# Two gated attention branches over 512 tokens, merged and projected

A Trainium2 kernel in Tile, and a series of changes to it. Each change is traced through the code, then its result is given.

The kernel projects 512 tokens of width 1024 into two attention branches, gates and merges their results, and multiplies by `w_out`, whose product is split into seven quadrant products. Several generators (`attention`, `gemms`, `cmp`, `x_rms`, `x_again`) are interleaved while the program is built; they issue the matmuls and transposes, and `Chain` objects issue the ScalarE, VectorE and GpSimd steps. Weights stream from HBM through `Stream`, which splits each tile of at most 512 columns into an `F32R` high part and a remainder, and `mm3` adds three products of these parts in PSUM. Buffers come from tagged pools with fixed slot counts, such as 45 for `att` and eight PSUM banks under tags `g`, `s`, `t` and `o`. Data dependences between tiles order the engines, while `room` and `release` hold back a claim until the earlier owner's last reader has been issued, and `ready` holds back a generator until a chain's steps have been issued.

## The inputs

The reference program's inputs, by name, type and shape:

~~~text
x: float32 [1, 512, 1024]
norm_w: float32 [1, 1024]
w_in: float32 [1, 1024, 5912]
q_norm_a: float32 [1, 64]
k_norm_a: float32 [1, 64]
q_norm_b: float32 [1, 64]
k_norm_cmp: float32 [1, 64]
k_norm_sel: float32 [1, 64]
k_norm_win: float32 [1, 64]
cmp_pos_k: float32 [1, 32, 64]
cmp_w1_k: float32 [1, 2048, 256]
cmp_w2_k: float32 [1, 256, 64]
cmp_pos_v: float32 [1, 32, 64]
cmp_w1_v: float32 [1, 2048, 256]
cmp_w2_v: float32 [1, 256, 64]
rel_bias: float32 [32, 16]
w_branch_a: float32 [1, 512, 1024]
w_branch_b: float32 [1, 512, 1024]
w_out: float32 [1, 1024, 1024]
~~~

## The kernel

This version passes the check below. Parts that the changes do not touch are left out, as marked.

~~~python
import heapq
import itertools
from collections import deque
from contextlib import ExitStack
import numpy as np
import concourse.bass as bass
import concourse.tile as tile
from concourse import mybir
from concourse._compat import with_exitstack
F32 = mybir.dt.float32
F32R = mybir.dt.float32r
AF = mybir.ActivationFunctionType
ALU = mybir.AluOpType
AX = mybir.AxisListType
S = 512
D = 1024
DH = 64
P = 128
NT = S // P
KT = D // P
NEG = -1e30
EPS = 1e-6
TW = 640
NG = 16
C32 = 32
CMPH = 256
COFF, NCST = {}, 0
# ... lines 28 to 30 left out
POFF = [0, 128, 384, 768]
WT = 512
NW = 8
AHEAD = 6
SLACK = 3e3
XSLACK = 4e3
BANKS = dict(a="g", b="g", c="gt")
YB = {"g3": (0, 1), 6: (2, 3)}
YA = {"g1": (0, 1), "g2": (2, 3)}
SEQ = ("z0", "g0", "z1", "g1", "g2", 0, 4, 1, "g3", 5, 2, 6, 3, 7)
ASUM = 62e3
ASTEP = 12e3
XPREP = (22e3, 12e3)
XSTEP = 3e3
XA = 0
LEAD = 17e3
RAWS = (6, 45)
NRAW, NATT = RAWS
LAND = 1000
SLOW = dict(D=1.01, A=1.01, P=1.05)
POWC = 180
CMARGIN = 1000
UNITS = 4
W1B = 2
SCRATCH = 2048
NWARM = 31
LAT = 60
SHARE_A = 1.1
SHARE_N = 0.7
SHARE_F = 1.1
SHARE_C = 1.0
LAG = 40000
XR = 6000.0
MARGIN = 600
XQ = 1200
QA, KA_, VA, ZA, QB, KC, VC, KSL, VSL, KWN, VWN, GB, ZB, GM = (
# ... lines 67 to 87 left out
def hybrid_kernel(ctx: ExitStack, tc: tile.TileContext, x, x0, xT, wtok, wchan, wz, wgate, gains, w1,
                  relone, wbr, wout, consts, out):
    nc = tc.nc
    cp = ctx.enter_context(tc.tile_pool(name="cp", bufs=1))
    wp = ctx.enter_context(tc.tile_pool(name="wp", bufs=NW))
    pg = ctx.enter_context(tc.tile_pool(name="pg", bufs=2, space=bass.MemoryType.PSUM))
    pss = ctx.enter_context(tc.tile_pool(name="pss", bufs=2, space=bass.MemoryType.PSUM))
    pst = ctx.enter_context(tc.tile_pool(name="pst", bufs=3, space=bass.MemoryType.PSUM))
    pso = ctx.enter_context(tc.tile_pool(name="pso", bufs=1, space=bass.MemoryType.PSUM))
    drp = ctx.enter_context(tc.tile_pool(name="drp", bufs=1, space=bass.MemoryType.DRAM))
    ET = mybir.EngineType
    ctx.enter_context(tc.manual_schedule(engines={ET.PE, ET.DVE, ET.Activation, ET.Pool, ET.SP}))
    uid = [0]
    def nm(s):
        uid[0] += 1
        return f"{s}{uid[0]}"
# ... lines 104 to 106 left out
    OUT = {"A": 105, "D": 85, "P": 30}
    done, marked = {}, {}
    ap_ = ctx.enter_context(tc.tile_pool(name="att", bufs=NATT))
    sp = ctx.enter_context(tc.tile_pool(name="sp", bufs=2))
    RES = {"g": (pg, 2), "s": (pss, 2), "t": (pst, 3), "o": (pso, 1), "sb": (sp, 3), "gmt": (sp, 3), "nraw": (sp, 2),
# ... lines 112 to 115 left out
    ENG = {"A": nc.scalar, "D": nc.vector, "d": nc.vector, "P": nc.gpsimd, "p": nc.gpsimd}
    lock = {"d": 0.0, "P": 0.0}
    def ca(n):
        return 93 + 0.834 * n
    def cap(n):
        return 51 + 0.834 * n
    def cd(n):
        return 65 + 1.045 * n
    def cg(n):
        return 180 + 2.08 * n
    def cm(n):
        return 4.5 + 0.4427 * n
    def either(n):
        return {"d": cd(n), "P": cg(n)}
    def ends(k, t, n):
# ... lines 131 to 135 left out
    class Chain:
        def __init__(c, t=None, held=False, slack=0.0):
            c.slack = slack
            c.t = now[0] if t is None else t
# ... lines 140 to 147 left out
        def do(c, cost, fn, frees=None, slot=None):
            c.q.append((cost, fn, frees, slot))
            if len(c.q) == 1 and not c.held:
                c.push()
            return c
        def mark(c, *names):
            def f():
                for n in names:
                    done[n] = c.t
                    for fn in marked.pop(n, ()):
                        fn()
            return c.do(None, f)
        @staticmethod
        def after_mark(name, fn):
            if name in done:
                fn()
            else:
                marked.setdefault(name, []).append(fn)
        def call(c, fn):
            return c.do(None, fn)
        def step(c):
# ... lines 169 to 180 left out
            else:
                if now[0] > 30e3:
                    cost = {k: n * SLOW[k.upper()] for k, n in cost.items()}
                end, k = min((ends(k, c.t, n), k) for k, n in cost.items())
                wait = free[k.upper()] - 40 - c.t
                if wait > 0 and c.slack > 0:
                    c.slack -= wait
# ... lines 188 to 198 left out
            if c.q:
                c.push()
        def ready(c):
            return None if c.q or c.held else c.t
    busy = []
    def dma(dst, src, n, t=None):
        nc.sync.dma_start(out=dst, in_=src)
        s, n = max(free["Q"], (now[0] if t is None else t) + 1000), max(450, n * P / 360)
        for a, b in busy:
            if a < s + n and b > s:
                n += min(n, b - s)
        free["Q"] = s + n
        return s + n + (LAND if now[0] > 30e3 else 1000)
# ... lines 212 to 215 left out
    def alloc(tag, name, shape=(P, 512), dt=F32):
        pool, n = RES[tag]
        t = pool.tile(list(shape), dt, name=nm(name), tag=tag, bufs=n)
        keep.append(t)
        h = held[tag]
        if len(h) >= n:
            h.remove(min((z for z in h if z[0] is not None), key=lambda z: z[0]))
        owner[id(t)] = o = [None, tag]
        h.append(o)
        return t
    def psum(tag, name, dt=F32):
        return alloc(tag, name, dt=dt)
    def release(t, when=None):
        o = owner[id(t)]
        o[0] = now[0] if when is None else when
        for c in waiters[o[1]]:
            c.t = max(c.t, o[0])
            c.push()
        waiters[o[1]].clear()
    def room(*tags):
        def f():
            r = 0.0
            for tag in tags:
                if len(held[tag]) >= RES[tag][1]:
                    t = [z[0] for z in held[tag] if z[0] is not None]
                    if not t:
                        return None
                    r = max(r, min(t))
            return r
        return f
    def need(*names):
        def f():
            t = [done.get(n) for n in names]
            return None if None in t else max(t)
        return f
    def all_of(*chains):
        def f():
            t = [c.ready() for c in chains]
            return None if None in t else max(t)
        return f
    W1_ = [None]
    class Stream:
# ... lines 258 to 260 left out
        def load(w, force=False):
            i = w.loaded
            if i < len(w.raws) and i - w.freed < (NRAW if force else w.bufs):
                src, n = w.raws[i]
                t = wp.tile([P, WT], F32, name=nm("wr"), tag="wraw", bufs=NRAW)[:, :n]
                w.raw[i] = t, dma(t, src, 4 * n)
                w.loaded += 1
        def used(w):
            w.freed += 1
            while w.loaded < len(w.raws) and w.loaded - w.freed < w.bufs:
                w.load()
        def split(w, upto):
            while len(w.chain) < min(upto, len(w.raws)):
                i = len(w.chain)
                if w.loaded <= i:
                    assert w.loaded - w.freed < NRAW
                    w.load(True)
                raw, t = w.raw[i]
                n = w.raws[i][1]
                hi, lo = w.mk_hi(i)[:, :n], w.mk_lo(i)[:, :n]
                w.out[i] = hi, lo
                c = w.chain[i] = Chain(max(now[0], t), slack=SLACK if w is not W1_[0] and now[0] > 30e3 else 0.0)
                def f(e, hi=hi, raw=raw):
                    if e is nc.scalar:
                        e.copy(hi, raw)
                    elif e is nc.vector:
                        e.tensor_copy(hi, raw)
                    else:
                        e.tensor_scalar(hi, raw, 1.0, 1.0, op0=ALU.mult, op1=ALU.mult)
                lead = i == 0 and w is not W1_[0]
                c.do({"D": cd(n)} if lead else {"A": ca(n), "P": 78 + n}, f).mark((w, 0, i))
                if lead:
                    c.call(lambda c=c: setattr(c, "t", max(c.t, 4600.0)))
                c.do({"D": cd(n)} if lead else either(n), lambda e, hi=hi, lo=lo, raw=raw: e.tensor_sub(lo, raw, hi.bitcast(F32))).mark((w, 1, i))
                c.call(w.used)
        def take(w, n, width):
            w.split(w.i + n)
            r = []
            for i in range(w.i, w.i + n):
                hi, lo = w.out.pop(i)
                r += [(hi[:, k:k + width], lo[:, k:k + width], w.chain[i])
                      for k in range(0, hi.shape[-1], width)]
            w.i += n
            return r
    def mm3(dst, sts, mvs, rows=1, start=True, stop=True, again=False):
        n = len(sts)
        cost = cm(dst.shape[-1]) * rows
        for k in range(0, n, rows):
            ks = range(k, k + rows)
            cs = {id(z[2]): z[2] for i in ks for z in (sts[i], mvs[i]) if z[2]}.values()
            if cs:
                yield all_of(*cs)
            for a, b in ((0, 0), (1, 0), (0, 1)):
                for i in ks:
                    nc.tensor.matmul(dst, sts[i][a], mvs[i][b], start=(start and i == a == b == 0),
                                     stop=(stop and i == n - 1 and b == 1), skip_group_check=again)
                if rows > 1 or b:
                    yield cost if rows > 1 else 3 * cost
    hh = cp.tile([P, KT, S], F32R, name="hh")
    hl = cp.tile([P, KT, S], F32R, name="hl")
    warm = cp.tile([P, 2], mybir.dt.bfloat16, name="warm")
    nc.gpsimd.memset(warm, 0.0)
    wcol = cp.tile([P, KT], F32, name="wcol")
    mhalf = cp.tile([P, 8], F32, name="mhalf")
    nc.gpsimd.memset(mhalf, -0.5)
    ones = cp.tile([P, 1], F32, name="ones")
    nc.gpsimd.memset(ones, 1.0)
    cst = cp.tile([P, NCST], F32, name="cst")
    gn = cp.tile([P, 6, DH], F32, name="gn")
    identr = cp.tile([P, P], F32R, name="identr")
    onesr = cp.tile([P, P], F32R, name="onesr")
    nc.vector.tensor_copy(onesr, ones.to_broadcast([P, P]))
    rx = cp.tile([P, NT], F32, name="rx")
    nrx = cp.tile([P, NT], F32, name="nrx")
    R = cp.tile([P, S], F32, name="R")
    w0 = wp.tile([P, WT], F32, name="wr0", tag="wraw", bufs=NRAW)
    nc.scalar.activation(R[:, :8], mhalf, AF.Exp)
    kcs = cp.tile([P, 2, 2, C32], F32R, name="kcs")
    gate = cp.tile([P, 24, NT], F32, name="gate")
# ... lines 340 to 348 left out
    w2t = cview("w2").rearrange("p (k a d) -> p k a d", k=2, a=2)
    def rsqrt_mean(c, dst, ss, n, w, parts=P):
        v = (lambda z: z() if callable(z) else z)
        c.do({"D": 70}, lambda e: e.tensor_scalar(v(ss), v(ss), 1.0 / n, EPS, op0=ALU.mult, op1=ALU.add))
        c.do({"p": 430 + POWC * w}, lambda e: e.tensor_tensor(v(dst), v(ss), mhalf[:parts, :w], op=ALU.pow))
    def att(name, dt=F32R):
        return ap_.tile([P, 512], dt, name=nm(name), tag="a")
# ... lines 356 to 366 left out
    pw = pg.tile([P, 512], F32, name="pw", tag="g")
# ... lines 368 to 389 left out
    def x_square(k):
        c, b = Chain(xat[k] + XQ), {}
        def f(e):
            b["t"] = alloc("gmt", "xsq") if k else sq_sum
            e.activation(b["t"], xts[k], AF.Square)
        def add():
            sums.do(None, lambda t=c.t: setattr(sums, "t", max(sums.t, t)))
            if k:
                sums.do(either(512), lambda e: e.tensor_add(sq_sum, sq_sum, b["t"]), lambda: b["t"])
            if k == KT - 1:
                sums.mark("sq")
# ... lines 401 to 421 left out
    def x_diag(c):
        c.call(lambda: setattr(c, "t", max(c.t, done["ident"])))
        c.do({"p": 160}, lambda e: e.tensor_scalar(nrx, rx, -1.0, 1.0, op0=ALU.mult, op1=ALU.mult))
        rh, rl = (cp.tile([P, NT], dt_, name=n_) for n_, dt_ in (("rxh", F32R), ("rxl", F32)))
# ... lines 426 to 450 left out
    ORDER_T = ("v", "qk0", "kc", "qk1", "vc", "kb", "qb", "vb", "za0", "za1", "za2", "za3")
# ... lines 452 to 454 left out
    wsum = {w: drp.tile([4, n_, P, 512], F32, name=nm("wsum")) for w, n_ in (("z", 2), (0, 4), (1, 4), (2, 4))}
    def quads(w):
        return wz if w == "z" else wgate[w] if w < 2 else wout
    def operand(p_, w, j):
        s_ = wsum[w]
        return {1: lambda: quads(w)[0, j], 2: lambda: quads(w)[1, j], 4: lambda: quads(w)[3, j], 5: lambda: s_[0, j], 6: lambda: s_[1, j],
                3: lambda: s_[2, j], 7: lambda: s_[3, j]}[p_]()
# ... lines 462 to 475 left out
    for q in SEQ:
        if q in range(8):
            tiles.append((wbr[q, 0], 512))
        else:
            tiles += [(operand(p_, "z" if q[0] == "z" else 0, int(q[1])), 512) for p_ in (1, 2, 6, 5, 7, 3, 4)]
    for j in range(4):
        for p_ in (1, 2):
            tiles.append((operand(p_, 1, j), 512))
        for p_ in (5, 6, 3, 7):
            tiles.append((operand(p_, 1, j), 512))
        tiles += [(wbr[j, 1], 512), (operand(4, 1, j), 512), (wbr[j + 4, 1], 512)]
    for p_ in (1, 2, 6, 5, 7, 3, 4):
        tiles += [(operand(p_, 2, k), 512) for k in range(4)]
    from_att = set()
    for n_ in ORDER_T:
        if n_ in tlay and tlay[n_][1] == KT:
            o_ = sum(len(tok_tiles(z)) if z in tlay else 2 for z in ORDER_T[:ORDER_T.index(n_)])
            from_att |= set(range(o_, o_ + KT, 2))
    W = Stream(tiles, NRAW - 1, lambda i: att("wh") if i in from_att else wp.tile([P, WT], F32R, name=nm("wh"), tag="whi"),
               lambda i: att("wl") if i in from_att else wp.tile([P, WT], F32R, name=nm("wl"), tag="wlo"))
    W1 = W1_[0] = Stream([(w1[kv, q], 512) for kv in range(2) for q in range(8)], 1, lambda i: att("vh"), lambda i: att("vl"))
    def ahead(f):
        W.split(W.i + min(4, int(f * 4 + 0.8)))
    def gemm_tok(name, emit, tags="gggg"):
        _, nt, n, kk = tlay[name]
        ws = []
        for t in range(NT):
            yield room(tags[t])
# ... lines 504 to 561 left out
    def val(z):
        return z() if callable(z) else z
    def split(ch, dst, src, frees=None):
        ch.do({"A": ca(256)}, lambda e: e.copy(dst[:, :, 0, :], val(src)))
        ch.do(either(256), lambda e: e.tensor_sub(dst[:, :, 1, :], val(src), dst[:, :, 0, :].bitcast(F32)), frees)
    def norm(ch, dst, ps, t, H, gi):
        b, n = {}, H * DH
        out = dst.bitcast(F32)[:, :n].rearrange("p (h d) -> p h d", d=DH)
        def f0(e):
            b["t"] = alloc("nraw", "nraw", (P, 8, DH))
            b["raw"] = b["t"][:, :H]
            b["ss"], b["r"] = (sp.tile([P, 8], F32, name=nm(z), tag=z, bufs=4)[:, :H] for z in ("nss", "nr"))
            e.activation(b["raw"], ps[:, :n].rearrange("p (h d) -> p h d", d=DH), AF.Copy, scale=rx[:, t:t + 1])
        ch.do({"A": 100 + cap(n)}, f0, ps, "nraw")
        ch.do({"A": ca(n)}, lambda e: e.activation(out, b["raw"], AF.Square))
        ch.do({"D": cd(n)}, lambda e: e.reduce_sum(b["ss"], out, axis=AX.X))
        rsqrt_mean(ch, lambda: b["r"], lambda: b["ss"], DH, H)
        ch.do(either(n), lambda e: e.tensor_mul(out, b["raw"], b["r"].unsqueeze(2).to_broadcast([P, H, DH])), lambda: b["t"])
        if gi == 1:
            z = out[:, 4:]
            ch.do(either(256), lambda e: e.tensor_mul(z, z, gn[:, 1, :].unsqueeze(1).to_broadcast([P, 4, DH])))
        elif gi:
            z = out.rearrange("p (a b) d -> p a b d", a=2)
            ch.do(either(256), lambda e: e.tensor_mul(z, z, gn[:, gi:gi + 2, :].unsqueeze(2).to_broadcast([P, 2, 2, DH])))
    def hl4(t):
        return t.rearrange("p (h s d) -> p h s d", s=2, d=DH)
    toks = {}
    def proj_norm(name, gi, tags="gggg"):
        toks[name] = [None] * NT
        def emit(t, ps):
            toks[name][t] = att(name, F32)
            ch = Chain(now[0] + 230)
            if name == "kb":
                e_ = sp.tile([P, 24], F32, name=nm("ge"), tag="ge", bufs=4)
                ch.do({"A": 164}, lambda e: e.activation(e_, ps[:, 256:280], AF.Exp, scale=nrx[:, t:t + 1]))
            norm(ch, toks[name][t], ps, t, 4 if name == "kb" else 8, gi)
            if name == "kb":
                def g1(e):
                    e.tensor_scalar_add(e_, e_, 1.0)
                    e.reciprocal(gate[:, :, t], e_)
                ch.do({"D": 300}, g1)
            ch.mark(f"{name}.{t}")
        yield from gemm_tok(name, emit, tags)
    vbs = [], []
    def proj_v(name, outs, first=False):
        for o in outs:
            toks[o] = [None] * NT
        def emit(t, ps):
            ch = Chain(now[0] + 230)
            for g in range(2 if name == "vb" else 0):
                if not t % 2:
                    vbs[g].append(att("vb"))
                dst = vbs[g][t // 2][:, t % 2 * 256:t % 2 * 256 + 256].rearrange("p (b s d) -> p b s d", s=2, d=DH)
                src, r = ps[:, :256].rearrange("p (b g d) -> p g b d", g=2, d=DH)[:, g], rx[:, t:t + 1]
                ch.do({"A": 252}, lambda e, dst=dst, src=src, r=r: e.activation(dst[:, :, 0, :], src, AF.Copy, scale=r))
                ch.do({"D": 200}, lambda e, dst=dst, src=src, r=r: e.scalar_tensor_tensor(
                    dst[:, :, 1, :], src, r, dst[:, :, 0, :].bitcast(F32), op0=ALU.mult, op1=ALU.subtract), ps if g else None)
            for i, o in enumerate(outs if name != "vb" else ()):
                toks[o][t] = att(o)
                dst, src, r = hl4(toks[o][t]), ps[:, 256 * i:256 * i + 256].rearrange("p (h d) -> p h d", d=DH), rx[:, t:t + 1]
                ch.do({"A": 358}, lambda e, dst=dst, src=src, r=r: e.activation(dst[:, :, 0, :], src, AF.Copy, scale=r))
                ch.do({"D": 396}, lambda e, dst=dst, src=src, r=r: e.scalar_tensor_tensor(
                    dst[:, :, 1, :], src, r, dst[:, :, 0, :].bitcast(F32), op0=ALU.mult, op1=ALU.subtract),
                    ps if i == len(outs) - 1 else None)
            ch.mark(*(f"{o}.{t}" for o in outs))
# ... lines 627 to 629 left out
    rtab = drp.tile([NG, 16, TW], F32, name="rtab")
# ... lines 631 to 642 left out
        def f():
            done["rtab"] = dma(rtab.rearrange("(two c) h v -> (c h) two v", two=2),
                               rt.unsqueeze(1).to_broadcast([P, 2, TW]), 5120)
            release(rt, now[0] + 2300)
        c.call(f)
    def load_bias(h):
        T = alloc("T", "T")
# ... lines 650 to 654 left out
    def compress_w(kv):
        st = xws[kv] = []
        b = {}
        def emit(ps):
            ch = Chain(now[0] + 230)
            for g in range(2):
                for l in range(2):
                    v = lambda z, g=g, l=l: z[g * 64:(g + 1) * 64, :].rearrange("p (j l) -> p l j", l=2)[:, l, :]
                    def f(e, g=g, l=l, v=v):
                        if not g and not l:
                            b["X"] = alloc("gmt", "X", (P, 2, 256))
                        e.tensor_mul(b["X"][64 * l:64 * l + 64, g, :], v(ps), v(R))
                    ch.do({"D": 335}, f, ps if g and l else None, None if g or l else "gmt")
            for i8 in range(2):
                XW = att("XW", F32).rearrange("p (i g c) -> p i g c", g=2, c=C32)
                ch.do({"p": 140}, lambda e, XW=XW: e.memset(XW[:, :, :, 31:32], 0.0))
                for g in range(2):
                    ch.do(either(248), lambda e, XW=XW, g=g, i8=i8: e.tensor_tensor(
                        XW[:, :, g, 0:31], b["X"][:, g, :].rearrange("p (c i) -> p i c", i=8)[:, :, i8:i8 + 31],
                        pos[:, kv, 8 * i8:8 * i8 + 8].unsqueeze(2).to_broadcast([P, 8, 31]), op=ALU.add),
                        (lambda: b["X"]) if i8 and g else None)
                for q in range(2):
                    xs = att("xs")
                    split(ch, xs.rearrange("p (i s c) -> p i s c", s=2, c=64),
                          XW[:, 4 * q:4 * q + 4].rearrange("p i g c -> p i (g c)"))
                    st.extend(xs[:, i * P:(i + 1) * P] for i in range(4))
            ch.mark(f"xw{kv}")
        yield from gemm_chan("kc" if kv == 0 else "vc", emit)
    def compress_h(kv):
# ... lines 684 to 708 left out
        t1 = sp.tile([P, P], F32, name=nm("gt"), tag="c2")
# ... lines 710 to 715 left out
        G = t1
        if kv:
            yield room("gmt")
            G = alloc("gmt", "Gv", (P, 4, 4, C32))
            ch.do({"D": 600}, lambda e: e.tensor_copy(
                G, t1.rearrange("p (q c) -> p q c", c=C32).unsqueeze(2).to_broadcast([P, 4, 4, C32])))
        yield ch.ready
        yield from (compress_v2 if kv else compress_k2)(G)
    def compress_k2(G):
        yield room("t")
        ps = psum("t", "pk2")
        for a in range(2):
            nc.tensor.matmul(ps[:64, :64], G[:, a * 64:(a + 1) * 64], w2t[:, 0, a, :], start=(a == 0), stop=(a == 1))
        yield 300
        kr = sp.tile([64, DH], F32, name="kr", tag="c4", bufs=1)
        sq = sp.tile([64, DH], F32, name="ksq", tag="c5", bufs=1)
        ss = sp.tile([64, 1], F32, name="kss", tag="nss", bufs=4)
        r = sp.tile([64, 1], F32, name="kr1", tag="nr", bufs=4)
        kh = sp.tile([64, 2, DH], F32, name="kh", tag="c6", bufs=1)
        ch = Chain(now[0] + 230)
        ch.do({"D": 135}, lambda e: e.tensor_scalar_mul(kr, ps[:64, :64], 0.5), ps)
        ch.do({"A": 220}, lambda e: e.activation(sq, kr, AF.Square, accum_out=ss))
        rsqrt_mean(ch, r, ss, DH, 1, 64)
        ch.do({"D": 135}, lambda e: e.scalar_tensor_tensor(kh[:, 0, :], kr, r, gn[:64, 3, :], op0=ALU.mult,
                                                           op1=ALU.mult))
        ch.do({"D": 135}, lambda e: e.tensor_copy(kh[:, 1, :], kh[:, 0, :]))
        yield ch.ready
        yield room("t")
        pt = psum("t", "pkt")
        nc.tensor.transpose(pt[:, :64], kh.rearrange("p s d -> p (s d)"), ident[:64, :64])
        yield 60
        kp = pt[:, :64].rearrange("p (g c) -> p g c", g=2)
        ch = Chain(now[0] + 230).do({"A": 130}, lambda e: e.copy(kcs[:, :, 0, :], kp))
        ch.do({"D": 132}, lambda e: e.tensor_sub(kcs[:, :, 1, :], kp, kcs[:, :, 0, :].bitcast(F32)), pt).mark("cmpk")
    vz = []
    def compress_v2(G):
        yield room("t")
        ps = psum("t", "pv2")
        for g in range(2):
            for a in range(2):
                nc.tensor.matmul(ps[:, g * 64:(g + 1) * 64], G[:, 2 * a + g].rearrange("p r c -> p (r c)"),
                                 w2t[:, 1, a, :], start=(a == 0), stop=(a == 1))
        yield 600
        release(G)
        vr = sp.tile([P, 2, DH], F32, name="vr", tag="c8", bufs=1)
        vh = att("vn")[:, :256].rearrange("p (g s d) -> p g s d", g=2, s=2)
        vt = att("vz").rearrange("p (g i d) -> p g i d", g=2, i=2)
        vz.extend(vt[:, g] for g in range(2))
        ch = Chain(now[0] + 230)
        ch.do({"D": 200}, lambda e: e.tensor_scalar_mul(vr, ps[:, :P].rearrange("p (g d) -> p g d", g=2), 0.5), ps)
        split(ch, vh, vr)
        for g in range(2):
            ch.do({"D": 335}, lambda e, g=g: e.tensor_mul(
                vz[g], vh[:, g].rearrange("p s d -> p (s d)").bitcast(F32).unsqueeze(1).to_broadcast([P, 2, P]),
                hmask.unsqueeze(2).to_broadcast([P, 2, P])))
        ch.mark("cmpv")
    def turn(name, col):
        pt = psum("t", "pq")
        for t in range(NT):
            nc.tensor.transpose(pt[:, t * P:(t + 1) * P], toks[name][t][:, col:col + P], ident)
        return pt
    def heads(name, i):
        return [toks[name][t][:, i * P:(i + 1) * P] for t in range(NT)]
    def copy_on(e, dst, src):
        e.copy(dst, src) if e is nc.scalar else e.tensor_copy(dst, src)
    def q_pair(box, name, col):
        yield room("t")
        pt = turn(name, col)
        yield 4 * 109
        qs = [att("qs") for _ in range(2)]
        c = Chain(now[0] + 230)
        for r, z in enumerate(qs):
            c.do({"A": 478}, lambda e, r=r, z=z: e.copy(z[0:64, :], pt[64 * r:64 * r + 64, :]))
        for r, z in enumerate(qs):
            c.do({"D": 602}, lambda e, r=r, z=z: e.tensor_sub(z[64:128, :], pt[64 * r:64 * r + 64, :], z[0:64, :].bitcast(F32)),
                 pt if r else None)
            box.append((z, c))
    def k_pair(boxes, name, col, firsts=None):
        yield room("t")
        pt = turn(name, col)
        yield 4 * 109
        c = Chain(now[0] + 230)
        kk = [(att("ks"), att("kx")) for _ in range(2)]
        for r, (ks, kx) in enumerate(kk):
            for i in range(2):
                c.do({"A": 478}, lambda e, r=r, z=ks[64 * i:64 * i + 64, :]: e.copy(z, pt[64 * r:64 * r + 64, :]))
        for r, (ks, kx) in enumerate(kk):
            c.do({"D": 602}, lambda e, r=r, ks=ks, kx=kx: e.tensor_sub(
                kx[0:64, :], pt[64 * r:64 * r + 64, :], ks[0:64, :].bitcast(F32)), pt if r else None)
        for r, (ks, kx) in enumerate(kk):
            c.do({"A": ca(512)}, lambda e, kx=kx: e.copy(kx[64:128, :], kx[0:64, :].bitcast(F32)))
            for i, z in enumerate((ks, kx) if firsts else ()):
                def f(e, dst=firsts[r][:, i, :], src=z[:, :P].bitcast(F32)):
                    if e is nc.scalar:
                        e.copy(dst, src)
                    else:
                        e.tensor_scalar(dst, src, 1.0, 1.0, op0=ALU.mult, op1=ALU.mult)
                c.do({"A": ca(P), "P": 78 + P}, f)
            boxes[r].append((ks, kx, c))
    class Unit:
        def __init__(u, q, ks, v, T, gate, first, last, before=None, after=None):
            u.q, u.ks, u.v, u.T, u.gate = q, ks, v, T, gate
            u.first, u.last, u.before, u.after = first, last, before, after
            u.c, u.p = {}, {}
            u.p0 = u.st = u.mate = u.both = None
        def stats(u):
            if u.st is None:
                u.st = sp.tile([P, 3, NT], F32, name=nm("sst"), tag="sst", bufs=4)
# ... lines 824 to 827 left out
        def qk(u, b):
# ... lines 829 to 852 left out
            u.c[b] = u.soft(c, b, z)
        def bias(u, c, b, sps, frees, T, last=False):
            z, L, st = {}, P * (b + 1), u.stats()
            def f(e):
# ... lines 857 to 863 left out
        def soft(u, c, b, z):
# ... lines 865 to 867 left out
            def f(e):
                if b == 0 and u.p0 is True:
                    u.p0 = alloc("p0", "p0", (P, P))
                e.activation(pv(), z["sb"][:, :L], AF.Exp, bias=st[:, 0, b:b + 1], scale=-1.0,
                             accum_out=st[:, 1, b:b + 1])
            c.do({"A": 279 + 0.834 * L}, f, lambda: z["sb"], "p0" if b == 0 and u.p0 is True else None)
            c.do({"D": 75}, lambda e: e.reciprocal(st[:, 2, b:b + 1], st[:, 1, b:b + 1]))
            c.do({"P": 315 + 0.834 * L}, lambda e: e.tensor_scalar(pv(), pv(), st[:, 2, b:b + 1], g, op0=ALU.mult,
                                                                   op1=ALU.mult))
            return c
        def tr(u, kb):
            yield all_of(*(u.c[b] for b in range(kb, NT)))
            yield room("t")
            pt = psum("t", "pt")
            for b in range(kb, NT):
                nc.tensor.transpose(pt[:, (b - kb) * P:(b - kb + 1) * P], u.p0 if u.p0 is not None and b == 0 else
                                    u.pb[:, POFF[b] + kb * P:POFF[b] + (kb + 1) * P], ident)
            if u.p0 is not None and kb == 0:
                release(u.p0)
            w = S - kb * P
            yield (4 - kb) * 109
            ch = Chain(now[0] + 230)
            z = {}
            if kb < 3:
                def f(e):
                    z["t"] = alloc("ph", "ph", dt=F32R)
                    z["w"] = z["t"][:, :w], sp.tile([P, S], F32R, name=nm("pl"), tag="pl", bufs=3)[:, :w]
                    e.copy(z["w"][0], pt[:, :w])
                ch.do({"A": cap(w)}, f, None, "ph")
                ch.do({"D": cd(w)}, lambda e: e.tensor_sub(z["w"][1], pt[:, :w], z["w"][0].bitcast(F32)), pt)
            else:
                def f(e):
                    z["t"] = alloc("pf", "pf", (P, P))
                    z["w"] = z["t"],
                    copy_on(e, z["t"], pt[:, :w])
                ch.do({"A": cap(P), "D": cd(P)}, f, pt, "pf")
                release(u.pb)
            u.p[kb] = z, ch
        def pv(u, kb):
            z, ch = u.p[kb]
            yield ch.ready
            ws = z["w"]
            if kb == 0 and u.first:
                yield room("o")
                O[0] = psum("o", "O")
            n = S - kb * P
            for i, w in enumerate(ws):
                v = u.v()[kb]
                nc.tensor.matmul(O[0][:, S - n:], v.bitcast(F32) if kb == 3 else v, w,
                                 start=(u.first and kb == 0 and i == 0), stop=(u.last and kb == 3 and not u.before))
            yield cm(n) * 2 if len(ws) > 1 else 216
# ... lines 919 to 923 left out
    O = [None]
# ... lines 925 to 935 left out
        def f(e):
            z["t"] = alloc("gmt", "ot", (DH, S))
            e.copy(z["t"], O[64:128, :])
        ch.do({"A": 478}, f, None, "gmt")
        def f(e):
            e.tensor_add(y[row:row + 64, :], O[0:64, :], z["t"])
            release(O, ch.t)
# ... lines 943 to 978 left out
    def nsa_units(g):
        us = []
        box = {"q": [], "k": kbox[g], "c": []}
        def pre0():
# ... lines 983 to 1007 left out
            m = sp.tile([P, 16], F32, name=nm("cm"), tag="cm")
            s3 = sc.rearrange("p i b c -> p (i b) c")
            bc = lambda z: z.unsqueeze(2).to_broadcast([P, 16, C32])
            den = sp.tile([P, 16], F32, name=nm("cd"), tag="cd")
# ... lines 1012 to 1021 left out
            def f(e):
                z["t"] = alloc("gmt", "pc", (P, NT, 4, C32))
                e.tensor_mul(z["t"].rearrange("p b i c -> p i b c"), sc, d4.unsqueeze(3).to_broadcast([P, 4, NT, C32]))
# ... lines 1025 to 1034 left out
        def pre1():
            yield toks_of("vb")
            yield need("cmpv")
            yield box["pcc"].ready
            for j in range(2):
                yield room("t")
                pt = psum("t", "pct", F32R)
                for b in range(NT):
                    nc.tensor.transpose(pt[:, b * P:(b + 1) * P],
                                        box["pcs"][j][:, b].rearrange("p i s c -> p (i s c)"), identr)
                yield 4 * 85
                ch = att("ch")
                box["c"].append((ch, Chain(now[0] + 230).do({"A": 478, "D": 600}, lambda e, ch=ch, pt=pt: copy_on(
                    e, ch, pt.bitcast(F32)), pt)))
        for i in range(4):
            h = 4 * g + i
            for br in range(2):
                def before(o, i=i):
                    ch, c = box["c"][i // 2]
                    yield c.ready
                    nc.tensor.matmul(o, vz[g][:, i % 2, :], ch, start=False, stop=True)
                    yield cm(S)
                def pre(i=i, h=h, br=br):
# ... lines 1058 to 1119 left out
        def emit(ps):
            b = {}
            def f(e):
                b["t"] = alloc("gmt", "th")
                e.activation(b["t"], z, AF.Tanh, scale=0.5)
            ch = Chain(now[0] + 230).do({"D": 602}, lambda e: e.tensor_mul(z, ps, R), ps)
            ch.do({"A": ca(512)}, f, None, "gmt")
            ch.do({"d": 602}, lambda e: e.scalar_tensor_tensor(z, b["t"], 1.0, z, op0=ALU.add, op1=ALU.mult),
                  lambda: b["t"])
            ch.mark(("zs", m, j)).call(lambda: y_try((m, j)))
# ... lines 1130 to 1148 left out
    TX = {}
    xsum = drp.tile([4, 4, P, 512], F32, name=nm("xsum"))
# ... lines 1151 to 1180 left out
    def x_again():
# ... lines 1182 to 1193 left out
        for k in range(4):
# ... lines 1195 to 1197 left out
            yield lambda t=now[0] + 1e3: t
    def gate_pair(w, j, early=False):
        t1, t2 = att("gm", F32), att("gm", F32)
        h = (slice(0, 256), slice(256, 512))
        raw = lambda k0, s: [(hh[:, k0 + k, s], hl[:, k0 + k, s], None) for k in range(4)]
        ps, ch, b = {}, {}, {}
        def run(p_, z_, first):
            ws = W.take(1, P)
            W.split(W.i + 4)
# ... lines 1207 to 1218 left out
            yield from mm3(ps[z_][:, :256], ws, mv, start=first, again=not first)
        def act(z_, name, col):
            def f(e):
                if name == "c1":
# ... lines 1223 to 1228 left out
        def z_end(k, t, c, neg):
            zs["b", k] = t
            e_ = {}
            def f(e):
                e_["t"] = alloc("gmt", "th")
                e.activation(e_["t"], t, AF.Tanh, scale=0.5)
# ... lines 1235 to 1237 left out
            c.mark(("zs", "b", k)).call(lambda: y_try(("b", k)))
        def end(k, t, c, scale):
            if w == "z":
                return z_end(j if k == j else j + 2, t, c, scale < 0)
# ... lines 1242 to 1318 left out
    def gemms():
# ... lines 1320 to 1346 left out
        pools += [sp.tile([P, S], F32R, name=nm("m"), tag="pl", bufs=3) for _ in range(3)]
# ... lines 1348 to 1389 left out
            _, hi, lo = ts[n_ // 2]
            mt[n_ + 1, k] = hi, lo, (c, d)[n_ // 2], 256 * (n_ % 2)
    def last(ms, xr):
        def st(p_, t):
            if p_ in (1, 2, 3):
                r, k0 = {1: (0, 0), 2: (0, 4), 3: (2, 4)}[p_]
                z = slice((r + t) * P, (r + t + 1) * P)
                return [(a[:, z], b[:, z], ch) for a, b, ch in ms[k0:k0 + 4]]
            r = []
            for k in range(4):
                hi, lo, ch, o = mt[{5: 1, 6: 2, 7: 3, 4: 4}[p_], k]
                z = slice(o + t * P, o + (t + 1) * P)
                r.append((hi[:, z], lo[:, z], ch))
            return r
        ps, rd = {}, {}
        tags = {"a": "ss", "c": "tt", "b": "to"}
        H = slice(0, 256), slice(256, 512)
        def add(z_, t, r, half, end, free, z):
            xv, n = xr[r, half][:, z], z.stop - z.start
            src = ps[z_, t]
            ch = Chain(now[0] + 230).do({"D": cd(n)}, lambda e: e.scalar_tensor_tensor(
                xv, src[:, z], -0.25 if half else 0.25, xv, op0=ALU.mult, op1=ALU.add), src if free else None)
            if end:
                ch.call(lambda: dma(out[r * P:(r + 1) * P, 512 * half + z.start:512 * half + z.stop], xv, 4 * n))
            return ch
        def out_of(p_, t):
            return {1: (t, 0, False, False), 5: (t + 2, 1, False, False), 6: (t + 2, 0, False, False), 3: (t + 2, 0, True, True),
                    7: (t + 2, 1, True, False), 2: (t, 0, True, True), 4: (t, 1, True, True)}[p_]
        def part(dst, p_, t, k, w, z, start, again):
            yield from mm3(dst[:, z], [st(p_, t)[k]], [(w[0][:, z], w[1][:, z], w[2])], start=start and not k, stop=(k == 3),
                           again=again)
            W.split(W.i + 4)
        full = slice(0, 512)
        for p_, z_, first in ((1, "a", True), (2, "c", True), (6, "a", False), (5, "b", True), (7, "a", False), (3, "b", False)):
            for k in range(4):
                if p_ == 2:
                    xr[k, 1] = att("xr", F32)
                    dma(xr[k, 1], x[k * P:(k + 1) * P, 512:], 2048)
                w = W.take(1, 512)[0]
                for t in range(2):
                    if not k:
                        if first:
                            yield room(tags[z_][t])
                            ps[z_, t] = psum(tags[z_][t], "po")
                        else:
                            yield rd[z_, t].ready
                    yield from part(ps[z_, t], p_, t, k, w, full, first, not first)
                    if k == 3:
                        rd[z_, t] = add(z_, t, *out_of(p_, t), full)
                        if (p_, t) == (7, 1):
                            add(z_, t, t, 1, False, False, H[1])
        ws = W.take(4, 512)
        for t, z_, z in ((0, "a", full), (1, "a", H[0]), (1, "d", H[1])):
            if z_ == "d":
                yield room("g")
                ps[z_, t] = psum("g", "po")
            else:
                yield rd[z_, t].ready
            for k in range(4):
                yield from part(ps[z_, t], 4, t, k, ws[k], z, z_ == "d", z_ == "a")
            add(z_, t, *out_of(4, t), z)
    def cmp():
        yield from compress_h(0)
        yield from compress_h(1)
        W.bufs = NRAW - 1
# ... lines 1455 to 1458 left out
    W.bufs += 1
    W.raw[0] = w0, 3500.0
    W.loaded = 1
    for k in range(1, KT):
# ... lines 1463 to 1474 left out
    A, F, C, X = Run(attention(), SHARE_A), Run(gemms(), SHARE_F), Run(cmp(), SHARE_C, CMARGIN), Run(x_rms(), 100.0)
    runs = [X, A, F, C, Run(x_again(), 100.0)]
    while any(r.live for r in runs):
        live = [r for r in runs if r.live]
        ws = [(r, r.wait()) for r in live]
        ok = ([r for r, w in ws if w is not None and w + r.margin <= now[0]] or
              [r for r, w in sorted(((r, w) for r, w in ws if w is not None and w <= now[0]), key=lambda z: z[1])[:1]])
# ... lines 1482 to 1499 left out
def _consts():
    i = np.arange(S)
    edges = np.array([16, 21, 27, 35, 46, 59, 77, 99, 128, 166, 216, 280, 363, 470])
    dist = S - 1 - i
    bucket = np.where(dist < 16, dist, 16 + (dist[:, None] >= edges[None, 1:]).sum(1))
    onehot = (np.arange(32)[:, None] == bucket[None, :]).astype(np.float32)
    ident = np.eye(P, dtype=np.float32)
    ii = np.concatenate([np.eye(64, dtype=np.float32)] * 2, 0)
    t = np.arange(NT)[None, :] * P + np.arange(P)[:, None]
    c = np.arange(C32)
    cmask = np.where(16 * c[None, None, :] + 31 <= t[:, :, None], 0.0, NEG).astype(np.float32)
    rowv = (t >= 31).astype(np.float32)
    hmask = (np.arange(P)[:, None] // 64 == np.arange(2)[None, :]).astype(np.float32)
    return onehot, dict(ident=ident, ii=ii, cmask=cmask.reshape(P, -1), rowv=rowv, hmask=hmask)
def _layout(inp):
# ... lines 1515 to 1518 left out
    for name, cols in tok_pieces().items():
        i0, nt, m, kk = lay[name]
        wtok[i0:i0 + nt, :, :kk * m] = w_in[:, cols].reshape(nt, kk, P, m).transpose(0, 2, 1, 3).reshape(nt, P, kk * m)
    ch = lambda w: w.reshape(-1, 4, P, P).transpose(0, 2, 1, 3).reshape(-1, P, 4 * P)
    wchan = np.stack([ch(w_in[:, c:c + P]) for c in chan_pieces().values()])
    wz = w_in[:, ZB:ZB + 512].reshape(2, 4, P, 2, 2, P).transpose(3, 0, 4, 2, 1, 5).reshape(4, 2, P, 512)
    wgate = w_in[:, GM:].reshape(2, 4, P, 2, 2, 4, P).transpose(3, 4, 0, 5, 2, 1, 6).reshape(2, 4, 4, P, 512)
    gains = np.concatenate([f[k][0] for k in ("q_norm_a", "k_norm_a", "q_norm_b", "k_norm_cmp",
                                               "k_norm_sel", "k_norm_win")])
    posT = np.stack([f[k][0].reshape(16, 2, DH).transpose(1, 2, 0).reshape(P, 16)
                     for k in ("cmp_pos_k", "cmp_pos_v")], 1)
    w1 = np.stack([f[k][0].reshape(8, 2, P, CMPH).transpose(0, 2, 1, 3).reshape(8, P, 512)
                   for k in ("cmp_w1_k", "cmp_w1_v")])
    w2 = np.stack([f[k][0].reshape(2, P, DH).transpose(1, 0, 2) for k in ("cmp_w2_k", "cmp_w2_v")], 1)
    wbr = np.stack([np.concatenate([ch(f[k][0][:, j * P:(j + 1) * P]) for k in ("w_branch_a", "w_branch_b")], 0)
                    for j in range(8)])
    wo = f["w_out"][0].reshape(2, 4, P, 2, 512).transpose(3, 0, 1, 2, 4).reshape(4, 4, P, 512)
    onehot, cd = _consts()
    cd.update(pos=posT.reshape(P, -1), w2=w2.reshape(P, -1))
    d = dict(x=f["x"][0], xT=f["x"][0].T[P:],
             x0=np.concatenate([f["norm_w"][0].reshape(KT, P).T, f["x"][0].T[:P]], 1), wtok=wtok, wchan=wchan, wz=wz, wgate=wgate, gains=gains, w1=w1,
             relone=np.tile(np.concatenate([np.tile(f["rel_bias"], 8), onehot], 1), (2, 1)), wbr=wbr, wout=wo,
             consts=np.concatenate([cd[k] for k in COFF], 1))
    return {k: np.ascontiguousarray(v) for k, v in d.items()}
_ORDER = ["x", "x0", "xT", "wtok", "wchan", "wz", "wgate", "gains", "w1", "relone", "wbr", "wout", "consts"]
def kernel(**inputs):
# ... lines 1545 to 1549 left out
    for name in _ORDER:
        a = lay[name]
        arrays[f"in_{name}"] = a
        args.append(nc.dram_tensor(f"in_{name}", a.shape, mybir.dt.from_np(a.dtype), kind="ExternalInput").ap())
    args.append(nc.dram_tensor("out_y", (S, D), F32, kind="ExternalOutput").ap())
# ... lines 1555 to 1559 left out
~~~

## The check

Each version is built for the chip and then run in the instruction-level simulator with its race detector on. The run must end, and the outputs must be finite and agree with the reference within bounds. A version can fail by a data race (a PSUM bank conflict among them), a semaphore race, a deadlock, NaN or inf, wrong values, a read of memory that it has not written, or a refusal by the build. The simulator fills memory that was never written with NaN and refuses most reads of bytes that still belong to an earlier tile. Tile gives a tile its slot at its first write; tiles of one tag take their slots in the order in which the code first writes them, while other ready work may be reordered; a deadlock over slots is found when the kernel is built.

## Change 1, to the kernel above

~~~diff
--- before.py
+++ after.py
@@ -727,11 +727,11 @@
         for a in range(2):
             nc.tensor.matmul(ps[:64, :64], G[:, a * 64:(a + 1) * 64], w2t[:, 0, a, :], start=(a == 0), stop=(a == 1))
         yield 300
-        kr = sp.tile([64, DH], F32, name="kr", tag="c4", bufs=1)
-        sq = sp.tile([64, DH], F32, name="ksq", tag="c5", bufs=1)
+        kq = sp.tile([P, 2, DH], F32, name="kr", tag="c2")
+        kr, sq = kq[:64, 0], kq[:64, 1]
         ss = sp.tile([64, 1], F32, name="kss", tag="nss", bufs=4)
         r = sp.tile([64, 1], F32, name="kr1", tag="nr", bufs=4)
-        kh = sp.tile([64, 2, DH], F32, name="kh", tag="c6", bufs=1)
+        kh = sp.tile([P, 2, DH], F32, name="kh", tag="c2")[:64]
         ch = Chain(now[0] + 230)
         ch.do({"D": 135}, lambda e: e.tensor_scalar_mul(kr, ps[:64, :64], 0.5), ps)
         ch.do({"A": 220}, lambda e: e.activation(sq, kr, AF.Square, accum_out=ss))
@@ -757,7 +757,7 @@
                                  w2t[:, 1, a, :], start=(a == 0), stop=(a == 1))
         yield 600
         release(G)
-        vr = sp.tile([P, 2, DH], F32, name="vr", tag="c8", bufs=1)
+        vr = sp.tile([P, 2, DH], F32, name="vr", tag="c2")
         vh = att("vn")[:, :256].rearrange("p (g s d) -> p g s d", g=2, s=2)
         vt = att("vz").rearrange("p (g i d) -> p g i d", g=2, i=2)
         vz.extend(vt[:, g] for g in range(2))
~~~

The change moves `kr`, `sq`, `kh` and `vr` from single-buffer tags of their own to tag `c2`, which `t1` already uses, with `kr` and `sq` sharing one tile. Two things are to be checked: whether each new `c2` tile's first write can wait for the last reader of its slot's earlier tile without a cycle, and whether the `[:64]` views cover only written bytes.

`sp` has `bufs=2`, and the `c2` tiles shown are first written in the order `t1` for `kv` 0, `kq`, `kh`, `t1` for `kv` 1, `vr`. `kh` reuses the first `t1`, whose last readers are the two matmuls on `G`; they write the `ps` from which `kr` is computed, ahead of any write of `kh` in `ch`.

The second `t1` reuses `kq`. Its last reader is the `scalar_tensor_tensor` into `kh[:, 0, :]`, which has left `ch` when `yield ch.ready` passes. `vr` reuses `kh`, whose last reader is the transpose in `compress_k2`, and `cmp` enters `compress_h(1)` only after `compress_h(0)` has returned. Every wait points at work issued earlier, so no cycle forms.

All these tiles take 512 bytes per partition. `kr` is written from `ps[:64, :64]`, and `Square` reads columns 0 to 63 while it writes `sq` in 64 to 127. Both halves of `kh` are written on 64 partitions, exactly what the transpose reads. Rows 64 to 127 have no reader, and `vr` is written whole.

Verdict: it passes the check.

Result: the version passed the check.

## Change 2, to the kernel above

~~~diff
--- before.py
+++ after.py
@@ -484,8 +484,8 @@
         for p_ in (5, 6, 3, 7):
             tiles.append((operand(p_, 1, j), 512))
         tiles += [(wbr[j, 1], 512), (operand(4, 1, j), 512), (wbr[j + 4, 1], 512)]
-    for p_ in (1, 2, 6, 5, 7, 3, 4):
-        tiles += [(operand(p_, 2, k), 512) for k in range(4)]
+    for p_, c in [(p_, c) for p_ in (1, 2) for c in range(2)] + [(p_, c) for c in range(2) for p_ in (5, 6, 3, 7, 4)]:
+        tiles += [(operand(p_, 2, 2 * c + i), 512) for i in range(2)]
     from_att = set()
     for n_ in ORDER_T:
         if n_ in tlay and tlay[n_][1] == KT:
@@ -1390,6 +1390,9 @@
             _, hi, lo = ts[n_ // 2]
             mt[n_ + 1, k] = hi, lo, (c, d)[n_ // 2], 256 * (n_ % 2)
     def last(ms, xr):
+        for t in range(NT):
+            xr[t, 1] = att("xr", F32)
+            dma(xr[t, 1], x[t * P:(t + 1) * P, 512:], 2048)
         def st(p_, t):
             if p_ in (1, 2, 3):
                 r, k0 = {1: (0, 0), 2: (0, 4), 3: (2, 4)}[p_]
@@ -1402,52 +1405,32 @@
                 r.append((hi[:, z], lo[:, z], ch))
             return r
         ps, rd = {}, {}
-        tags = {"a": "ss", "c": "tt", "b": "to"}
-        H = slice(0, 256), slice(256, 512)
-        def add(z_, t, r, half, end, free, z):
-            xv, n = xr[r, half][:, z], z.stop - z.start
-            src = ps[z_, t]
-            ch = Chain(now[0] + 230).do({"D": cd(n)}, lambda e: e.scalar_tensor_tensor(
-                xv, src[:, z], -0.25 if half else 0.25, xv, op0=ALU.mult, op1=ALU.add), src if free else None)
+        tags = {("a", 0): "ss", ("a", 1): "tt", ("b", 0): "to", ("c", 0): "to", ("b", 1): "gg", ("c", 1): "gg"}
+        def add(c, z_, t, r, half, end=False, free=False):
+            xv = xr[r, half][:, c * 256:(c + 1) * 256]
+            src = ps[z_, c, t]
+            ch = Chain(now[0] + 230).do({"D": 335}, lambda e: e.scalar_tensor_tensor(
+                xv, src[:, :256], -0.25 if half else 0.25, xv, op0=ALU.mult, op1=ALU.add), src if free else None)
             if end:
-                ch.call(lambda: dma(out[r * P:(r + 1) * P, 512 * half + z.start:512 * half + z.stop], xv, 4 * n))
+                ch.call(lambda: dma(out[r * P:(r + 1) * P, (c + 2 * half) * 256:(c + 2 * half + 1) * 256], xv, 1024))
             return ch
-        def out_of(p_, t):
-            return {1: (t, 0, False, False), 5: (t + 2, 1, False, False), 6: (t + 2, 0, False, False), 3: (t + 2, 0, True, True),
-                    7: (t + 2, 1, True, False), 2: (t, 0, True, True), 4: (t, 1, True, True)}[p_]
-        def part(dst, p_, t, k, w, z, start, again):
-            yield from mm3(dst[:, z], [st(p_, t)[k]], [(w[0][:, z], w[1][:, z], w[2])], start=start and not k, stop=(k == 3),
-                           again=again)
-            W.split(W.i + 4)
-        full = slice(0, 512)
-        for p_, z_, first in ((1, "a", True), (2, "c", True), (6, "a", False), (5, "b", True), (7, "a", False), (3, "b", False)):
-            for k in range(4):
-                if p_ == 2:
-                    xr[k, 1] = att("xr", F32)
-                    dma(xr[k, 1], x[k * P:(k + 1) * P, 512:], 2048)
-                w = W.take(1, 512)[0]
-                for t in range(2):
-                    if not k:
-                        if first:
-                            yield room(tags[z_][t])
-                            ps[z_, t] = psum(tags[z_][t], "po")
-                        else:
-                            yield rd[z_, t].ready
-                    yield from part(ps[z_, t], p_, t, k, w, full, first, not first)
-                    if k == 3:
-                        rd[z_, t] = add(z_, t, *out_of(p_, t), full)
-                        if (p_, t) == (7, 1):
-                            add(z_, t, t, 1, False, False, H[1])
-        ws = W.take(4, 512)
-        for t, z_, z in ((0, "a", full), (1, "a", H[0]), (1, "d", H[1])):
-            if z_ == "d":
-                yield room("g")
-                ps[z_, t] = psum("g", "po")
-            else:
-                yield rd[z_, t].ready
-            for k in range(4):
-                yield from part(ps[z_, t], 4, t, k, ws[k], z, z_ == "d", z_ == "a")
-            add(z_, t, *out_of(4, t), z)
+        rest = ((5, "b", True), (6, "a", False), (3, "b", False), (7, "a", False), (4, "a", False))
+        for c, p_, z_, first in ([(c, *z) for z in ((1, "a", True), (2, "c", True)) for c in range(2)] +
+                                 [(c, *z) for c in range(2) for z in rest]):
+            ws = W.take(2, 256)
+            for t in range(2):
+                if first:
+                    tag = tags[z_, c][t]
+                    yield room(tag)
+                    ps[z_, c, t] = psum(tag, "po")
+                elif (z_, c, t) in rd:
+                    yield rd[z_, c, t].ready
+                yield from mm3(ps[z_, c, t][:, :256], st(p_, t), ws, start=first, again=not first)
+                W.split(W.i + 4 + 2 * t)
+                r, half, end, free = {1: (t, 0, False, False), 5: (t + 2, 1, False, False), 6: (t + 2, 0, False, False),
+                                      3: (t + 2, 0, True, True), 7: (t + 2, 1, True, False), 2: (t, 0, True, True),
+                                      4: (t, 1, True, True)}[p_]
+                rd[z_, c, t] = add(c, z_, t, r, half, end, free)
     def cmp():
         yield from compress_h(0)
         yield from compress_h(1)
@@ -1532,7 +1515,7 @@
     w2 = np.stack([f[k][0].reshape(2, P, DH).transpose(1, 0, 2) for k in ("cmp_w2_k", "cmp_w2_v")], 1)
     wbr = np.stack([np.concatenate([ch(f[k][0][:, j * P:(j + 1) * P]) for k in ("w_branch_a", "w_branch_b")], 0)
                     for j in range(8)])
-    wo = f["w_out"][0].reshape(2, 4, P, 2, 512).transpose(3, 0, 1, 2, 4).reshape(4, 4, P, 512)
+    wo = f["w_out"][0].reshape(2, 2, 2, P, 2, 2, 256).transpose(4, 0, 5, 1, 3, 2, 6).reshape(4, 4, P, 512)
     onehot, cd = _consts()
     cd.update(pos=posT.reshape(P, -1), w2=w2.reshape(P, -1))
     d = dict(x=f["x"][0], xT=f["x"][0].T[P:],
~~~

The change lays out `wout` in 256-column blocks, rewrites `last` to compute them in a new pass order with new PSUM tags, and loads every `xr[t, 1]` at its start. Two things are to be checked: whether the PSUM and `att` slots that `last` claims become free without work queued behind them, and whether `tiles`, `wo` and `W.take(2, 256)` agree on order and columns.

Each PSUM claim in `last` follows `yield room(tag)`, which returns `None` until a slot is unclaimed or its owner's release has been issued. The claims are `s`, `s`, then `t`, `t` for `a`, and `t`, `o`, then `g`, `g` for `c`: 2 + 3 + 1 + 2 = 8 banks. Sums `b` reuse the banks of `c`, which product 2 frees through `(t, 0, True, True)`. Those adds need only sums already issued, so none waits for `b`. For `att`, `last` reads at most 8 pairs of `ms`, 8 pairs behind `mt` and 4 `xr` tiles: 36 of 45 slots. The early claims therefore need none of the operands that the products behind them release.

`tiles` lists products 1 and 2 for both `c`, then 5, 6, 3, 7, 4 for each `c`. The loop walks the same 14 passes, two tiles each. The axes of `wo` become column half, row half, `c`, `i`, partition, block, 256. Tile `2 * c + i` thus holds row blocks `2i` and `2i + 1`. `W.take(2, 256)` yields blocks 0 to 3, matching `st`, and the columns land at `(c + 2 * half) * 256`.

Verdict: it passes the check.

Result: the version passed the check.

## Change 3, to the kernel above

~~~diff
--- before.py
+++ after.py
@@ -484,8 +484,8 @@
         for p_ in (5, 6, 3, 7):
             tiles.append((operand(p_, 1, j), 512))
         tiles += [(wbr[j, 1], 512), (operand(4, 1, j), 512), (wbr[j + 4, 1], 512)]
-    for p_ in (1, 2, 6, 5, 7, 3, 4):
-        tiles += [(operand(p_, 2, k), 512) for k in range(4)]
+    for p_, c in [(p_, c) for p_ in (1, 2) for c in range(2)] + [(p_, c) for c in range(2) for p_ in (5, 6, 3, 7, 4)]:
+        tiles += [(operand(p_, 2, 2 * c + i), 512) for i in range(2)]
     from_att = set()
     for n_ in ORDER_T:
         if n_ in tlay and tlay[n_][1] == KT:
@@ -566,30 +566,37 @@
         ch.do(either(256), lambda e: e.tensor_sub(dst[:, :, 1, :], val(src), dst[:, :, 0, :].bitcast(F32)), frees)
     def norm(ch, dst, ps, t, H, gi):
         b, n = {}, H * DH
-        out = dst.bitcast(F32)[:, :n].rearrange("p (h d) -> p h d", d=DH)
         def f0(e):
             b["t"] = alloc("nraw", "nraw", (P, 8, DH))
             b["raw"] = b["t"][:, :H]
             b["ss"], b["r"] = (sp.tile([P, 8], F32, name=nm(z), tag=z, bufs=4)[:, :H] for z in ("nss", "nr"))
             e.activation(b["raw"], ps[:, :n].rearrange("p (h d) -> p h d", d=DH), AF.Copy, scale=rx[:, t:t + 1])
         ch.do({"A": 100 + cap(n)}, f0, ps, "nraw")
-        ch.do({"A": ca(n)}, lambda e: e.activation(out, b["raw"], AF.Square))
-        ch.do({"D": cd(n)}, lambda e: e.reduce_sum(b["ss"], out, axis=AX.X))
+        def square(e):
+            b["sq"] = alloc("gmt", "nsq")
+            e.activation(b["sq"][:, :n].rearrange("p (h d) -> p h d", d=DH), b["raw"], AF.Square)
+        ch.do({"A": ca(n)}, square, None, "gmt")
+        ch.do({"D": cd(n)}, lambda e: e.reduce_sum(b["ss"], b["sq"][:, :n].rearrange("p (h d) -> p h d", d=DH), axis=AX.X),
+              lambda: b["sq"])
         rsqrt_mean(ch, lambda: b["r"], lambda: b["ss"], DH, H)
-        ch.do(either(n), lambda e: e.tensor_mul(out, b["raw"], b["r"].unsqueeze(2).to_broadcast([P, H, DH])), lambda: b["t"])
+        ch.do(either(n), lambda e: e.tensor_mul(b["raw"], b["raw"], b["r"].unsqueeze(2).to_broadcast([P, H, DH])))
         if gi == 1:
-            z = out[:, 4:]
-            ch.do(either(256), lambda e: e.tensor_mul(z, z, gn[:, 1, :].unsqueeze(1).to_broadcast([P, 4, DH])))
+            z = lambda: b["raw"][:, 4:]
+            ch.do(either(256), lambda e: e.tensor_mul(z(), z(), gn[:, 1, :].unsqueeze(1).to_broadcast([P, 4, DH])))
         elif gi:
-            z = out.rearrange("p (a b) d -> p a b d", a=2)
-            ch.do(either(256), lambda e: e.tensor_mul(z, z, gn[:, gi:gi + 2, :].unsqueeze(2).to_broadcast([P, 2, 2, DH])))
+            z = lambda: b["raw"].rearrange("p (a b) d -> p a b d", a=2)
+            ch.do(either(256), lambda e: e.tensor_mul(z(), z(), gn[:, gi:gi + 2, :].unsqueeze(2).to_broadcast([P, 2, 2, DH])))
+        def move():
+            ch.t = dma(dst.bitcast(F32)[:, :n], b["raw"].rearrange("p h d -> p (h d)"), 4 * n, ch.t)
+            release(b["t"], ch.t)
+        ch.call(move)
     def hl4(t):
         return t.rearrange("p (h s d) -> p h s d", s=2, d=DH)
     toks = {}
     def proj_norm(name, gi, tags="gggg"):
         toks[name] = [None] * NT
         def emit(t, ps):
-            toks[name][t] = att(name, F32)
+            toks[name][t] = att(name)
             ch = Chain(now[0] + 230)
             if name == "kb":
                 e_ = sp.tile([P, 24], F32, name=nm("ge"), tag="ge", bufs=4)
@@ -769,10 +776,12 @@
                 vz[g], vh[:, g].rearrange("p s d -> p (s d)").bitcast(F32).unsqueeze(1).to_broadcast([P, 2, P]),
                 hmask.unsqueeze(2).to_broadcast([P, 2, P])))
         ch.mark("cmpv")
+    def turned(n):
+        return 109 * n
     def turn(name, col):
-        pt = psum("t", "pq")
+        pt = psum("t", "pq", F32R)
         for t in range(NT):
-            nc.tensor.transpose(pt[:, t * P:(t + 1) * P], toks[name][t][:, col:col + P], ident)
+            nc.tensor.transpose(pt[:, t * P:(t + 1) * P], toks[name][t][:, col:col + P], identr)
         return pt
     def heads(name, i):
         return [toks[name][t][:, i * P:(i + 1) * P] for t in range(NT)]
@@ -781,27 +790,27 @@
     def q_pair(box, name, col):
         yield room("t")
         pt = turn(name, col)
-        yield 4 * 109
+        yield turned(4)
         qs = [att("qs") for _ in range(2)]
         c = Chain(now[0] + 230)
         for r, z in enumerate(qs):
-            c.do({"A": 478}, lambda e, r=r, z=z: e.copy(z[0:64, :], pt[64 * r:64 * r + 64, :]))
+            c.do({"A": 478}, lambda e, r=r, z=z: e.copy(z[0:64, :], pt[64 * r:64 * r + 64, :].bitcast(F32)))
         for r, z in enumerate(qs):
-            c.do({"D": 602}, lambda e, r=r, z=z: e.tensor_sub(z[64:128, :], pt[64 * r:64 * r + 64, :], z[0:64, :].bitcast(F32)),
+            c.do({"D": 602}, lambda e, r=r, z=z: e.tensor_sub(z[64:128, :], pt[64 * r:64 * r + 64, :].bitcast(F32), z[0:64, :].bitcast(F32)),
                  pt if r else None)
             box.append((z, c))
     def k_pair(boxes, name, col, firsts=None):
         yield room("t")
         pt = turn(name, col)
-        yield 4 * 109
+        yield turned(4)
         c = Chain(now[0] + 230)
         kk = [(att("ks"), att("kx")) for _ in range(2)]
         for r, (ks, kx) in enumerate(kk):
             for i in range(2):
-                c.do({"A": 478}, lambda e, r=r, z=ks[64 * i:64 * i + 64, :]: e.copy(z, pt[64 * r:64 * r + 64, :]))
+                c.do({"A": 478}, lambda e, r=r, z=ks[64 * i:64 * i + 64, :]: e.copy(z, pt[64 * r:64 * r + 64, :].bitcast(F32)))
         for r, (ks, kx) in enumerate(kk):
             c.do({"D": 602}, lambda e, r=r, ks=ks, kx=kx: e.tensor_sub(
-                kx[0:64, :], pt[64 * r:64 * r + 64, :], ks[0:64, :].bitcast(F32)), pt if r else None)
+                kx[0:64, :], pt[64 * r:64 * r + 64, :].bitcast(F32), ks[0:64, :].bitcast(F32)), pt if r else None)
         for r, (ks, kx) in enumerate(kk):
             c.do({"A": ca(512)}, lambda e, kx=kx: e.copy(kx[64:128, :], kx[0:64, :].bitcast(F32)))
             for i, z in enumerate((ks, kx) if firsts else ()):
@@ -1042,7 +1051,7 @@
                 for b in range(NT):
                     nc.tensor.transpose(pt[:, b * P:(b + 1) * P],
                                         box["pcs"][j][:, b].rearrange("p i s c -> p (i s c)"), identr)
-                yield 4 * 85
+                yield turned(4)
                 ch = att("ch")
                 box["c"].append((ch, Chain(now[0] + 230).do({"A": 478, "D": 600}, lambda e, ch=ch, pt=pt: copy_on(
                     e, ch, pt.bitcast(F32)), pt)))
@@ -1390,6 +1399,9 @@
             _, hi, lo = ts[n_ // 2]
             mt[n_ + 1, k] = hi, lo, (c, d)[n_ // 2], 256 * (n_ % 2)
     def last(ms, xr):
+        for t in range(NT):
+            xr[t, 1] = att("xr", F32)
+            dma(xr[t, 1], x[t * P:(t + 1) * P, 512:], 2048)
         def st(p_, t):
             if p_ in (1, 2, 3):
                 r, k0 = {1: (0, 0), 2: (0, 4), 3: (2, 4)}[p_]
~~~

The change reorders the `wout` tiles, loads `xr[t, 1]` at the start of `last`, and has `norm` copy its result by `dma` into `F32R` token tiles that `turn` transposes with `identr`. Two things are to be checked: whether the tile order in `tiles` matches the order in which `last` takes them, and whether the `F32` bits from `move` may feed the `F32R` transpose.

`tiles` now holds the `wout` operands as pairs of `operand(p_, 2, 2 * c + i)`: product 1 in full, product 2 in full, then two tiles each of 5, 6, 3, 7, 4, and then their other two. `Stream.take` hands tiles out by position alone. The loop in `last` still runs the products 1, 2, 6, 5, 7, 3, 4, with four tiles for each.

The first eight tiles agree. Product 6 then receives tiles 0 and 1 of 5 followed by 0 and 1 of 6. Product 5 receives 3 and 7; product 7 receives 4 and 5; product 3 starts with two tiles of 6, and product 4 with two of 7. Of the last 20 tiles 16 are wrong. Only the rows below 256 of the left column half, made from products 1 and 2, stay right; a chip would compute the same wrong numbers.

`move` copies `F32` to `dst.bitcast(F32)`, and `turn` transposes matching `F32R` operands, which the Trainium skill's page "PSUM — Partial Sum Buffer" says are written uncast. The early `xr[t, 1]` loads are merely repeated under `if p_ == 2:`. The output fails the bound through the weight order.

Verdict: it gives wrong values.

Result: the version gave wrong values.

~~~text
output 0 (1, 512, 1024): relative error 2.255e+00 (under 2e-2 is asked for); farthest at (0, 160, 678): -77.96089935302734 for 5.26987886428833
~~~
